# A change to a kernel

A Trainium2 kernel in raw Bass. Each change is traced through the code before it is run; then its result is given, and at the end why.

## The inputs

From the reference program:

~~~python
D_MODEL = 1024
BATCH = 1
SEQ = 256
DEPTH = 1
GRID_W = 64
NA_HEADS = 8
NA_HEAD_DIM = 64
NA_ROWS = 8
NA_COLS = 16
SWA_Q_HEADS = 8
SWA_KV_HEADS = 2
SWA_HEAD_DIM = 64
SWA_WINDOW = 128
SWA_BLOCK = 128
ROPE_THETA = 10000.0
N_EXPERTS = 32
TOP_K = 4
D_FF_EXPERT = 1024
SWIGLU_LIMIT = 7.0
SWIGLU_ALPHA = 1.702
EXPERT_BLOCK = 256
RMS_EPS = 1e-5
NA_WIDTH = NA_HEADS * NA_HEAD_DIM
SWA_Q_WIDTH = SWA_Q_HEADS * SWA_HEAD_DIM
SWA_KV_WIDTH = SWA_KV_HEADS * SWA_HEAD_DIM
IN_SIZES = (NA_WIDTH, NA_WIDTH, NA_WIDTH, SWA_Q_WIDTH, SWA_KV_WIDTH, SWA_KV_WIDTH, D_MODEL, D_MODEL)
D_IN = sum(IN_SIZES)
IN_SPLITS = tuple(int(v) for v in np.cumsum(IN_SIZES)[:-1])
kernel_name = 'hybrid_natten_swa_moe_encoder'
_drawn_inputs = setup_inputs
def setup_inputs(seed: int = 0) -> dict:
    key = jax.random.key(seed)
    ks = jax.random.split(key, 18)
    f32 = jnp.float32
    def nrm(k, shape, scale):
        return jax.random.normal(k, shape, f32) * scale
    return {
        'x': nrm(ks[0], (BATCH, SEQ, D_MODEL), 1.0),
        'norm1_g': 1.0 + nrm(ks[1], (DEPTH, D_MODEL), 0.02),
        'w_in': nrm(ks[2], (DEPTH, D_MODEL, D_IN), D_MODEL ** -0.5),
        'b_in': nrm(ks[3], (DEPTH, D_IN), 0.02),
        'na_rpb': nrm(ks[4], (DEPTH, NA_HEADS, 2 * NA_ROWS - 1, 2 * NA_COLS - 1), 0.5),
        'swa_sinks': nrm(ks[5], (DEPTH, SWA_Q_HEADS), 1.0),
        'w_up_a': nrm(ks[6], (DEPTH, NA_WIDTH, D_MODEL), NA_WIDTH ** -0.5),
        'w_up_b': nrm(ks[7], (DEPTH, SWA_Q_WIDTH, D_MODEL), SWA_Q_WIDTH ** -0.5),
        'w_out': nrm(ks[8], (DEPTH, D_MODEL, D_MODEL), D_MODEL ** -0.5),
        'norm2_g': 1.0 + nrm(ks[9], (DEPTH, D_MODEL), 0.02),
        'w_router': nrm(ks[10], (DEPTH, D_MODEL, N_EXPERTS), D_MODEL ** -0.5),
        'b_router': nrm(ks[11], (DEPTH, N_EXPERTS), 0.01),
        'w1': nrm(ks[12], (DEPTH, N_EXPERTS, D_MODEL, 2 * D_FF_EXPERT), D_MODEL ** -0.5),
        'b1': nrm(ks[13], (DEPTH, N_EXPERTS, 2 * D_FF_EXPERT), 0.02),
        'w2': nrm(ks[14], (DEPTH, N_EXPERTS, D_FF_EXPERT, D_MODEL), D_FF_EXPERT ** -0.5),
        'b2': nrm(ks[15], (DEPTH, N_EXPERTS, D_MODEL), 0.02),
        'final_g': 1.0 + nrm(ks[16], (D_MODEL,), 0.02),
    }
def setup_inputs(seed=0):
    import zlib
    import numpy as np
    out = dict(_drawn_inputs(seed))
    spreads = {}
    factors = {'swa_sinks': 64.0,
     'b1': 14.988,
     'b2': 17.365,
     'final_g': 23.39,
     'norm1_g': 3.84,
     'norm2_g': 4.646,
     'b_router': 5.13}
    for name, (base, spread) in spreads.items():
        noise = np.random.default_rng([zlib.crc32(name.encode()), seed]).standard_normal(out[name].shape)
        drawn = base * np.exp(spread * noise) if base else spread * noise
        out[name] = __import__('jax').numpy.asarray(drawn.astype(out[name].dtype))
    for name, factor in factors.items():
        out[name] = (out[name] * factor).astype(out[name].dtype)
    return out
~~~

## The kernel

This version passes the check below. Parts that the changes do not touch are left out, as marked.

~~~python
from contextlib import ExitStack
import numpy as np
import concourse.bass as bass
from concourse import mybir
F32 = mybir.dt.float32
BF16 = mybir.dt.bfloat16
I32 = mybir.dt.int32
ALU = mybir.AluOpType
ACT = mybir.ActivationFunctionType
AX = mybir.AxisListType
P = 128
D = 1024
T = 256
MT = T // P
KD = D // P
GRID_W, ROWS, NA_ROWS, NA_COLS = 64, 4, 8, 16
HEADS, DH = 8, 64
NA_W = HEADS * DH
KV_HEADS = 2
WINDOW = 128
THETA = 10000.0
E, TOPK, FF = 32, 4, 1024
LIMIT, ALPHA, EPS = 7.0, 1.702, 1e-5
D_IN = 3 * NA_W + NA_W + 2 * KV_HEADS * DH + 2 * D
SCALE = DH ** -0.5
CW = 256
SLOT_F = 2048
SLOTS = 12
N_IN = D_IN // CW
N_UP = 4
N_OUT = D // CW
PRE = N_IN + N_UP + N_OUT
PAIR_F = 2 * SLOT_F
PAIRS = SLOTS // 2
W1_CH, W2_CH = D // (2 * P), FF // (4 * P)
HELD = 10
HELD_EARLY = 6
CAP = 64
PARTS = 3
OVER = 16
OVER_MAX = T * TOPK // (CAP + 1)
NBC = E + OVER
DR = 6
RPB_W = 2 * NA_COLS - 1
# ... lines 45 to 51 stand in the diff
CONST = {}
_at = 0
for _n, _w in _W_KEPT + _W_ATTN:
    CONST[_n] = slice(_at, _at + _w)
    _at += _w
CONST_W = _at
def shape_constants():
    c = np.zeros((P, CONST_W), np.float32)
    half = DH // 2
# ... lines 61 to 78 left out
    col = i % GRID_W
    first = np.clip(col - NA_COLS // 2, 0, GRID_W - NA_COLS)[:, None]
# ... lines 81 to 85 left out
    c[:, CONST["swa_mask"]] = np.where(np.abs(k - q) <= WINDOW, 0.0, NEG).reshape(P, MT * T)
    c[:, CONST["before"]] = i[:, None] < i[None, :]
    c[:, CONST["slot"]] = i[None, :] % CAP
# ... lines 89 to 94 stand in the diff
        self.eng, self.sem, self.base, self.n = eng, sem, 0, 0
    def link(self, ins):
# ... lines 97 to 103 stand in the diff
            return ctx.enter_context(nc.sbuf_tensor(name, shape, dt))
        def sem(name):
            return ctx.enter_context(nc.semaphore(name))
        ring = sb("ring", [P, SLOTS, SLOT_F])
        cst = sb("cst", [P, KEPT_W])
        hT = sb("hT", [P, KD, T])
        h2 = hT[:].rearrange("p k t -> p (k t)").rearrange("p (m d) -> p m d", m=MT)
# ... lines 111 to 116 left out
            return arena[:, left[0] - n:left[0]]
# ... lines 118 to 133 stand in the diff
        kaT = cut(1024, 1024).rearrange("p (b t) -> p b t", t=T)
        oT = cut(2048, 2048).rearrange("p (b t) -> p b t", t=T)
        xg = cut(0, 512)
        xgT = cut(512, 512)
# ... lines 138 to 140 left out
        down_s = cut(3072, 512)
        scatT = cut(3584, 256)
        pick = cut(3840, 128).rearrange("p (m s) -> p m s", m=MT)
# ... lines 144 to 147 left out
        kraw = sb("kraw", [P, T])
# ... lines 149 to 156 left out
        b2_sb = tables[0:E, 0:D]
# ... lines 158 to 163 left out
        vec = sb("vec", [P, n_vec])
        gf_b = held[:, 0, 0:D]
        sink_b = sb("sink_b", [P, HEADS])
# ... lines 167 to 173 stand in the diff
        mx = sb("mx", [P, 2, 2])
# ... lines 175 to 181 stand in the diff
        neg_top = sb("neg_top", [P, MT])
        g_sum = sb("g_sum", [P, MT])
        above = sb("above", [P, MT, E])
        equal = sb("equal", [P, MT, E])
        nth = sb("nth", [P, MT, E])
        chosen = sb("chosen", [P, MT, E])
        place = sb("place", [P, MT, NBC])
        share = sb("share", [P, MT, NBC])
        is_exp = sb("is_exp", [PARTS * E, NBC])
        shareT, placeT = rtmp[0:E, 0, :], rtmp[0:E, 1, :]
# ... lines 192 to 194 left out
        over = sb("over", [E, OVER])
        ctrl = sb("ctrl", [1, OVER + 1], I32)
        b1_pick = sb("b1_pick", [PARTS * E, CAP], BF16)
        bank = ctx.enter_context(nc.psum_tensor("bank", [P, 8, 512], F32))
        quarter = lambda b: bank[:, b, :].rearrange("p (a t) -> p a t", t=P)
        half_ = lambda b: bank[:, b, :].rearrange("p (a t) -> p a t", t=T)
# ... lines 201 to 207 stand in the diff
        ident_landed, consts_landed, vec_landed = sem("ident_landed"), sem("consts_landed"), sem("vec_landed")
        kept_consts_landed, held_landed = sem("kept_consts_landed"), sem("held_landed")
# ... lines 210 to 212 left out
        route_landed, b1_landed, b2_landed = sem("route_landed"), sem("b1_landed"), sem("b2_landed")
        b1_split = sem("b1_split")
        landed = [sem(f"chunk_landed{n}") for n in range(SLOTS)]
        pair_landed = [sem(f"pair_landed{n}") for n in range(PAIRS)]
        chunk_used = sem("chunk_used")
        dve_step = sem("dve_step")
        pool_step = sem("pool_step")
        ones_set, ssq_act = sem("ones_set"), sem("ssq_act")
        msq_ready, rstd_ready = sem("msq_ready"), sem("rstd_ready")
        proj_read_dve, proj_read_act = sem("proj_read_dve"), sem("proj_read_act")
        masked_bias, rope_done, rope_ready = sem("masked_bias"), sem("rope_done"), sem("rope_ready")
# ... lines 224 to 231 stand in the diff
        tr_done, tr_ready, list_done, ctrl_ready = sem("tr_done"), sem("tr_ready"), sem("list_done"), sem("ctrl_ready")
        pick_ready, pick_g_ready, b1_pick_ready = sem("pick_ready"), sem("pick_g_ready"), sem("b1_pick_ready")
        xg_done, xg_ready, xgT_done, xgT_ready = sem("xg_done"), sem("xg_ready"), sem("xgT_done"), sem("xgT_ready")
# ... lines 235 to 241 stand in the diff
            if at.start < KEPT_W:
                return cst[:, at]
            return attn_cst[:, at.start - KEPT_W:at.stop - KEPT_W]
        def slot_of(chunk):
            return chunk % SLOTS
        def landings(chunk):
            return 16 * (chunk // SLOTS + 1)
# ... lines 249 to 254 left out
        BLK = W1_CH + W2_CH
# ... lines 256 to 263 left out
        LAST_PLAIN = TURN_C[-1]
# ... lines 265 to 273 stand in the diff
            return half_(BF)[:, 1, :] if (c, a) == (0, 1) else half_(c % 3)[:, a, :]
        block = ctx.enter_context(nc.Block())
        @block.sync
        def _(sp):
            for n, ks in enumerate(FIRST):
                cols = slice(ks.start * CW, ks.stop * CW)
                sp.dma_start(xT[:, ks, :], xT_in[:, ks, :]).then_inc(xT_landed[n], 16)
                sp.dma_start(ring[:, 0, cols], w_in[0][:, cols]).then_inc(first_landed[n] if n < 2 else landed[0], 16)
# ... lines 282 to 289 left out
            for n in range(1, PRE):
                if n >= SLOTS:
                    sp.wait_ge(chunk_used, n - SLOTS + 1)
                sp.dma_start(ring[:, slot_of(n), :], chunk_source(n)).then_inc(landed[slot_of(n)], 16)
                if n == 2:
                    sp.dma_start(attn_cst, consts[:, KEPT_W:]).then_inc(consts_landed, 16)
# ... lines 296 to 306 stand in the diff
                    sp.wait_ge(scores_done, UNITS)
                    for part in range(PARTS):
                        sp.dma_start(b1_raw[part * E:(part + 1) * E, :], b1[0]).then_inc(b1_landed, 16)
# ... lines 310 to 312 left out
            def load_held(first, last):
                for n in range(first, last):
                    sp.dma_start(held[:, n, :], pair_source(E - HELD + n, BLK - 1, slice(SLOT_F, PAIR_F))).then_inc(held_landed, 16)
            def load_expert(e, blk, has_held=False):
                for c in range(BLK):
                    cols = slice(0, SLOT_F if has_held and c == BLK - 1 else PAIR_F)
                    sp.wait_ge(chunk_used, used_before(blk, c))
                    sp.dma_start(pairs[:, pair_of(c), cols], pair_source(e, c, cols)).then_inc(pair_landed[c], 16)
            sp.wait_ge(o_ready, UNITS)
            load_held(0, HELD_EARLY)
# ... lines 323 to 333 stand in the diff
                load_expert(blk, blk, has_held=True)
            sp.wait_ge(chunk_used, PRE + (E - HELD + 1) * BLK)
            sp.dma_start(gf_b, bcast(final_g, 0, D)).then_inc(final_g_landed, 16)
            sp.wait_ge(ctrl_ready, 1)
# ... lines 338 to 350 left out
            sp.wait_ge(out_stored, 2 * 16 * MT)
        @block.gpsimd
        def _(pool):
            pool.memset(ones[:], 1.0).then_inc(ones_set, 1)
            pool.memset(minus_half[:], -0.5).then_inc(pool_step, 1)
            pool.wait_ge(pool_step, 1)
            def power(n, tiles, count):
                pool.wait_ge(msq_ready, count)
                pool.tensor_tensor(rstd[:, n, tiles], msq[:, n, tiles], minus_half[:, tiles], ALU.pow).then_inc(rstd_ready, 1)
# ... lines 360 to 362 left out
            for hd in range(HEADS):
                v = na_bias[:, hd, :].rearrange("p (a c) -> p a c", c=GRID_W)
# ... lines 365 to 375 stand in the diff
        def _(pe):
            def project_first():
                w = ring[:, 0, :].rearrange("p (k n) -> p k n", n=CW)
                for n, ks in enumerate(FIRST):
                    pe.wait_ge(first_landed[n] if n < 2 else landed[0], 16)
# ... lines 381 to 386 left out
                last.then_inc(chunk_used, 1)
            def sum_squares():
                pe.wait_ge(ones_set, 1)
                pe.wait_ge(sq_sum_ready, 1)
                for m in range(MT):
                    last = pe.matmul(bank[:, BQ, m:m + 1], sq_sum[:, m * P:(m + 1) * P], ones[:, 0:1], start=True, stop=True)
                last.then_inc(ssq_done, 1)
# ... lines 394 to 398 left out
            def project(c):
# ... lines 400 to 406 left out
                dst = half_(c % 3)
# ... lines 408 to 429 left out
            def scores(u):
# ... lines 431 to 437 left out
                for qt in range(MT):
                    for i in range(2):
                        rows = slice(DH * i, DH * i + DH)
# ... lines 441 to 458 left out
            def attend(u):
# ... lines 460 to 465 left out
                for kt in range(2):
                    for i in range(2):
                        col = (2 * pair + i) * DH if u < 4 else NA_W + pair // 2 * DH
# ... lines 469 to 496 left out
            for n in range(N_UP):
# ... lines 498 to 501 left out
                if n == 1:
                    pe.wait_ge(o_ready, UNITS)
                    pe.wait_ge(proj_read_act, N_IN - 2 - GATE_C)
                if n == 2:
                    pe.wait_ge(proj_read_act, N_IN - GATE_C)
                w = ring[:, slot_of(c), :].rearrange("p (k n) -> p k n", n=512)
                pe.wait_ge(landed[slot_of(c)], landings(c))
                for j in range(4):
                    for k in range(4):
# ... lines 511 to 574 stand in the diff
                        last = pe.matmul(bank[CAP * a:CAP * (a + 1), BX, :], pick[:, m, :],
                                         h2[:, m, a * 512:(a + 1) * 512], start=m == 0, stop=m == 1)
                last.then_inc(xg_done, 1)
            def turn(dst, src, n, done):
# ... lines 579 to 589 stand in the diff
                    pe.wait_ge(extra_ready, 1)
                    pe.matmul(bank[0:E, BH, 0:1], C("before")[0:E, 0:E], extra[:, 0:1],
# ... lines 592 to 598 left out
                if step == 2:
                    pe.wait_ge(tr_ready, 2)
                    for m in range(MT):
                        tok = slice(m * P, (m + 1) * P)
# ... lines 603 to 607 left out
                    pe.matmul(bank[0:1, BH, 5 * OVER:5 * OVER + 1], extra[:, 0:1], ones[0:E, 0:1],
                              start=True, stop=True).then_inc(list_done, 1)
            def scatter(closes=False):
# ... lines 611 to 617 stand in the diff
                if not closes:
                    last.then_inc(scatter_done, 1)
            parts = [(BG, 0), (BG, 1), (BU, 0), (BU, 1)]
# ... lines 621 to 628 left out
            def expert_block(b, first=False, half=None):
# ... lines 630 to 655 left out
                for f in range(FF // P):
# ... lines 657 to 662 left out
                    if f == TURN_F:
                        pe.wait_ge(xg_ready, b + 2)
# ... lines 665 to 670 left out
                    if f % 4 == 3:
                        last.then_inc(chunk_used, 1)
                if first:
                    pe.wait_ge(b2_landed, 16)
                    add_b2()
# ... lines 676 to 692 stand in the diff
            with pe.Fori(0, HELD) as i:
                expert_block(i + (E - HELD), half=i)
# ... lines 695 to 705 left out
        def _(dve):
            ch = Chain(dve, dve_step)
            def norm1():
# ... lines 709 to 721 left out
                    last = dve.tensor_scalar(diag[:, m, :], C("ident"), rstd[:, 0, m:m + 1], None, ALU.mult)
# ... lines 723 to 726 left out
                scale = kraw[:].rearrange("p (o t) -> p o t", o=1).to_broadcast([P, 2, T])
# ... lines 728 to 730 left out
            def read_projection(c):
                dve.wait_ge(chunk_used, c + 1)
                src = half_(c % 3)
                if c in (4, 5):
                    col = slice((c - 4) * CW, (c - 3) * CW)
# ... lines 736 to 816 left out
            dve.wait_ge(b1_landed, 16 * PARTS)
            mid, low = slice(E, 2 * E), slice(2 * E, 3 * E)
            ch.link(dve.tensor_copy(b1_parts, b1_raw))
            ch.link(dve.tensor_tensor(b1_raw, b1_raw, b1_parts, ALU.subtract))
            dve.tensor_copy(b1_parts[mid, :], b1_raw[mid, :])
# ... lines 822 to 827 stand in the diff
                ga, gb = gates[:, 4 * hf:4 * hf + 4, :], gates[:, KD + 4 * hf:KD + 4 * hf + 4, :]
                lifted = lambda b: bank[:, b:b + 2, :].rearrange("p b (a t) -> p (b a) t", t=T)
                dve.wait_ge(chunk_used, N_IN + 2 * hf + 1)
                dve.tensor_tensor(ga, ga, lifted(UPB[2 * hf]), ALU.mult)
# ... lines 832 to 859 stand in the diff
                last = dve.max(top8[:, m, :], logit[:, m, :])
            ch.link(last)
            dve.tensor_scalar(neg_top[:], top8[:, :, 0], -1.0, None, ALU.mult).then_inc(top_ready, 1)
# ... lines 863 to 866 left out
            for m in range(MT):
                last = dve.tensor_tensor_scan(nth[:, m, :], ones[:, 0:E], equal[:, m, :], n_gt[:, m:m + 1],
                                              ALU.mult, ALU.add)
            ch.link(last)
# ... lines 871 to 890 stand in the diff
            make_pick(bass.ds(0, 1))
            for part in range(PARTS):
                rows = slice(part * E, (part + 1) * E)
# ... lines 894 to 899 stand in the diff
            ch.link(dve.reciprocal(g_sum[:], g_sum[:]))
            inv = g_sum[:].rearrange("p (m o) -> p m o", o=1).to_broadcast([P, MT, E])
            ch.link(dve.tensor_tensor(share[:, :, 0:E], share[:, :, 0:E], inv, ALU.mult))
            def count_blocks():
# ... lines 904 to 909 left out
                dve.tensor_tensor(extra[:, 0:1], extra[:, 1:2], extra[:, 3:4], ALU.add).then_inc(extra_ready, 1)
# ... lines 911 to 913 left out
                ch.link(dve.tensor_scalar(from_j[:], C("over")[0:E, :], extra[:, 1:2], None, ALU.subtract))
# ... lines 915 to 931 left out
            def expert_block(b, first=False):
# ... lines 933 to 935 left out
                    last = dve.tensor_scalar(pick_g[:, m, :], C("slot"), place[:, m, one], share[:, m, one],
                                             ALU.is_equal, ALU.mult)
# ... lines 938 to 945 left out
                dve.wait_ge(chunk_used, b * BLK + PRE + W1_CH)
                dve.tensor_scalar(gate_s, bank[:, BG, :], LIMIT, None, ALU.min).then_inc(gate_ready, 1)
# ... lines 948 to 951 left out
                dve.tensor_tensor(hid, up_s, sig_s, ALU.mult).then_inc(hid_ready, 1)
# ... lines 953 to 958 stand in the diff
                assert ch.n == STEPS
            expert_block(0, first=True)
# ... lines 961 to 963 left out
            with dve.If(n_over > 0):
# ... lines 965 to 967 left out
                    dve.nop()
                dve.nop()
            dve.wait_ge(final_g_landed, 16)
            for m in range(MT):
                dve.wait_ge(ssq_act, 2 + m)
                dve.tensor_scalar(msq[:, 2, m:m + 1], ssq[:, 2, m:m + 1], 1.0 / D, EPS,
                                  ALU.mult, ALU.add).then_inc(msq_ready, 1)
# ... lines 975 to 981 stand in the diff
            act.dma_start(vec[:], vec_in).then_inc(vec_landed, 16)
            act.dma_start(C("ident"), consts[:, CONST["ident"]]).then_inc(ident_landed, 16)
            act.dma_start(v_bias[:, 0:NA_W], bcast(b_in, 2 * NA_W, NA_W)).then_inc(attn_small_landed, 16)
            act.dma_start(v_bias[:, NA_W:], bcast(b_in, 4 * NA_W + P, P)).then_inc(attn_small_landed, 16)
            act.dma_start(sink_b[:], bcast(swa_sinks, 0, HEADS)).then_inc(attn_small_landed, 16)
            for n, ks in enumerate(FIRST):
                act.wait_ge(xT_landed[n], 16)
                act.activation(square[:, ks, :], xT[:, ks, :], ACT.Square).then_inc(square_done, 1)
# ... lines 990 to 1013 left out
            for c in range(N_IN + 1):
# ... lines 1015 to 1021 left out
                if c == LAST_PLAIN:
# ... lines 1023 to 1043 stand in the diff
            last.then_inc(top_exp, 1)
# ... lines 1045 to 1056 stand in the diff
                               ACT.Identity).then_inc(half_placed, 1)
            def expert_block(b):
                act.wait_ge(gate_ready, b + 1)
                act.activation(sig_s, gate_s, ACT.Sigmoid, scale=ALPHA).then_inc(sigm_ready, 1)
                copy_gathered(b + 1)
# ... lines 1062 to 1068 stand in the diff
            act.wait_ge(held_landed, 16 * HELD)
            with act.Fori(0, HELD) as i:
# ... lines 1071 to 1074 left out
            with act.If(n_over > 0):
                with act.Fori(0, OVER_MAX) as j:
                    with act.If(j < n_over):
                        expert_block(j + E)
                    act.nop()
# ... lines 1080 to 1086 stand in the diff
def tiles_of(inputs):
    def rows_and_columns(w, n, width):
# ... lines 1089 to 1100 left out
    vec = np.concatenate([np.asarray(inputs[n])[0] for n in ("b_in", "norm1_g", "norm2_g")])
# ... lines 1102 to 1108 left out
def kernel(**inputs):
    import concourse.bacc as bacc
    from concourse.bass_utils import run_bass_kernel_spmd
    nc = bacc.Bacc("TRN2", target_bir_lowering=False, num_devices=1, dynamic_dma_scratch_size=1024)
# ... lines 1113 to 1119 stand in the diff
    build_block(nc, *args, out)
    r = run_bass_kernel_spmd(nc, [arrays], core_ids=[0])
    return r.results[0]["out_0"]
~~~

## The check

Each version is built for the chip and then run in the instruction-level simulator with its race detector on. The run must end, and the outputs must be finite and agree with the reference within bounds. A version can fail by a data race, a semaphore race, a deadlock, NaN or inf, wrong values, a read of memory that it has not written, or a refusal by the build. The simulator fills memory that was never written with NaN and refuses most reads of bytes that still belong to an earlier tile.

## Change 1, to the kernel above

~~~diff
--- before.py
+++ after.py
@@ -45,7 +45,7 @@
 RPB = (2 * NA_ROWS - 1) * RPB_W
 NEG = -1.0e30
 FAR = 4096.0
-_W_KEPT = [("ident", P), ("before", P), ("slot", P), ("over", OVER), ("expert", 1), ("groups", PARTS * E)]
+_W_KEPT = [("ident", P), ("before", P), ("slot", P), ("over", OVER), ("expert", 1), ("groups", PARTS * E), ("fold", E)]
 _W_ATTN = [("rot", P), ("dup", 2 * P), ("dup_rot", 2 * P), ("cos", T), ("sin", T), ("na_mask", GRID_W),
            ("swa_mask", MT * T)]
 KEPT_W, ATTN_W = (sum(w for _, w in part) for part in (_W_KEPT, _W_ATTN))
@@ -89,6 +89,7 @@
     c[:, CONST["over"]] = np.arange(OVER)[None, :]
     c[:, CONST["expert"]] = i[:, None]
     c[:, CONST["groups"]] = i[:, None] == np.arange(PARTS * E)[None, :] % E
+    c[:, CONST["fold"]] = i[:, None] % E == np.arange(E)[None, :]
     return c
 class Chain:
     def __init__(self, eng, sem):
@@ -97,7 +98,7 @@
         ins.then_inc(self.sem, 1)
         self.n += 1
         self.eng.wait_ge(self.sem, self.base + self.n)
-def build_block(nc, consts, vec_in, xT_in, x_in, norm1_g, w_in, b_in, na_rpb, swa_sinks, w_up_a, w_up_b, w_out,
+def build_block(nc, consts, vec_in, xT_in, norm1_g, w_in, b_in, na_rpb, swa_sinks, w_up_a, w_up_b, w_out,
                 norm2_g, w_router, b_router, w1, b1, w2, b2, final_g, out):
     with ExitStack() as ctx:
         def sb(name, shape, dt=F32):
@@ -118,16 +119,13 @@
         def late_buf(n):
             right[0] -= n
             return arena[:, right[0]:right[0] + n]
-        x = late_buf(MT * D).rearrange("p (m d) -> p m d", m=MT)
-        g2_b = late_buf(D)
-        UNTIL_NORM2 = 2
+        xT = late_buf(KD * T).rearrange("p (k t) -> p k t", t=T)
         wr = late_buf(KD * E).rearrange("p (k e) -> p k e", e=E)
         gates = late_buf(2 * KD * T).rearrange("p (k t) -> p k t", t=T)
-        xT = x.rearrange("p m d -> p (m d)").rearrange("p (k t) -> p k t", t=T)
         xg1 = gates[:, 0:KD, :]
         square = hT
         merged = gates[:, 0:KD, :]
-        x2T = gates[:, KD:2 * KD, :]
+        x2_sq = gates[:, KD:2 * KD, :]
         work = sb("work", [P, 4224])
         cut = lambda a, n: work[:, a:a + n]
         qaT = cut(0, 1024).rearrange("p (b t) -> p b t", t=T)
@@ -167,7 +165,6 @@
         br_b = sb("br_b", [P, E])
         ones = sb("ones", [P, P])
         minus_half = sb("minus_half", [P, MT])
-        ssq_part = sb("ssq_part", [P, N_OUT, MT])
         ssq = sb("ssq", [P, 3, MT])
         msq = sb("msq", [P, 3, MT])
         rstd = sb("rstd", [P, 3, MT])
@@ -175,7 +172,7 @@
         neg_mx = sb("neg_mx", [P, 2, 2])
         den = sb("den", [P, 2, 2])
         e_sink = sb("e_sink", [P, 2, 2])
-        logT = kraw[0:E, :]
+        logT = kraw
         logit = sb("logit", [P, MT, E])
         top8 = sb("top8", [P, MT, 8])
         n_gt = sb("n_gt", [P, MT])
@@ -201,7 +198,6 @@
         rank_done = sem("rank_done")
         xT_landed = [sem(f"xT_landed{n}") for n in range(3)]
         first_landed = [sem(f"first_chunk_landed{n}") for n in range(2)]
-        x_landed = sem("x_landed")
         xg1_ready, square_done, sq_sum_ready = sem("xg1_ready"), sem("square_done"), sem("sq_sum_ready")
         ssq_done, diag_ready, scale_done = sem("ssq_done"), sem("diag_ready"), sem("scale_done")
         hT_scaled = sem("hT_scaled")
@@ -224,8 +220,9 @@
         scores_done, max_ready, exp_ready = sem("scores_done"), sem("max_ready"), sem("exp_ready")
         prob_ready, probT_done, probT_ready = sem("prob_ready"), sem("probT_done"), sem("probT_ready")
         o_done, o_ready, sig_ready = sem("o_done"), sem("o_ready"), sem("sig_ready")
-        merged_ready, x2_ready = sem("merged_ready"), sem("x2_ready")
-        h2_ready, x2T_done, x2T_ready = sem("h2_ready"), sem("x2T_done"), sem("x2T_ready")
+        merged_ready, out_block_done = sem("merged_ready"), sem("out_block_done")
+        x2T_ready, x2_sq_ready, x2_sum_ready = sem("x2T_ready"), sem("x2_sq_ready"), sem("x2_sum_ready")
+        x2_turned, x2n_ready, wr_ready, x2_ssq_done = sem("x2_turned"), sem("x2n_ready"), sem("wr_ready"), sem("x2_ssq_done")
         logT_done, logT_ready, log_done = sem("logT_done"), sem("logT_ready"), sem("log_done")
         top_ready, top_exp, chosen_ready, count_done = sem("top_ready"), sem("top_exp"), sem("chosen_ready"), sem("count_done")
         place_ready, extra_ready, start_done = sem("place_ready"), sem("extra_ready"), sem("start_done")
@@ -235,7 +232,6 @@
         gate_ready, sigm_ready, hid_ready = sem("gate_ready"), sem("sigm_ready"), sem("hid_ready")
         hidT_done, hidT_ready = sem("hidT_done"), sem("hidT_ready")
         scatT_done, scatT_ready, down_ready, scatter_done = sem("scatT_done"), sem("scatT_ready"), sem("down_ready"), sem("scatter_done")
-        sum_started = sem("sum_started")
         y_done, out_ready, out_stored = sem("y_done"), sem("out_ready"), sem("out_stored")
         def C(name):
             at = CONST[name]
@@ -265,9 +261,10 @@
         BS, BT, BO, BK = 3, 5, 7, 3
         BF, BQ, BR = 4, 6, 7
         UPB = [4, 2, 0, 6]
-        OUTB = [2, 3, 0, 1]
+        OUTB = [2, 3, 0]
         FIRST = [slice(0, 2), slice(2, 4), slice(4, KD)]
-        BG, BU, BX, BH = 4, 5, 6, 7
+        BG, BU, BX, BH = 0, 1, 2, 3
+        BY, LOG, LOGN, SSQ, RANK = 4, 1, 2, 0, 0
         def bcast(v, at, n):
             return bass.AP(v.tensor, at, [[0, P], [1, n]])
         def projected(c, a):
@@ -296,11 +293,7 @@
                     sp.dma_start(cst[:, P:], consts[:, P:KEPT_W]).then_inc(kept_consts_landed, 16)
                 if n == 3:
                     sp.dma_start(tables[:], na_rpb).then_inc(bias_landed, 16)
-                if n == SLOTS:
-                    sp.wait_ge(hT_scaled, KD)
-                    sp.dma_start(x, x_in[0].rearrange("(m p) d -> p m d", p=P)).then_inc(x_landed, 16)
                 if n == 8:
-                    sp.dma_start(g2_b, bcast(norm2_g, 0, D)).then_inc(route_landed, 16)
                     sp.dma_start(wr[:], w_router[0].rearrange("(k p) e -> p k e", p=P)).then_inc(route_landed, 16)
                     sp.dma_start(br_b[:], bcast(b_router, 0, E)).then_inc(route_landed, 16)
                 if n == PRE - 2:
@@ -323,11 +316,8 @@
             load_expert(0, 0)
             sp.wait_ge(b1_split, 1)
             sp.dma_start(b2_sb, b2[0]).then_inc(b2_landed, 16)
-            sp.wait_ge(logT_done, 1)
-            load_held(HELD_EARLY, HELD - UNTIL_NORM2)
-            sp.wait_ge(h2_ready, MT)
-            sp.wait_ge(sum_started, 1)
-            load_held(HELD - UNTIL_NORM2, HELD)
+            sp.wait_ge(x2_ssq_done, 1)
+            load_held(HELD_EARLY, HELD)
             with sp.Fori(1, E - HELD) as blk:
                 load_expert(blk, blk)
             with sp.Fori(E - HELD, E) as blk:
@@ -365,11 +355,6 @@
                 mask = C("na_mask").rearrange("p (o c) -> p o c", o=1).to_broadcast([P, DR, GRID_W])
                 pool.tensor_tensor(v, v, mask, ALU.add).then_inc(masked_bias, 1)
             power(1, slice(0, MT), 2)
-            pool.wait_ge(route_landed, 48)
-            pool.wait_ge(rstd_ready, 2)
-            pool.tensor_tensor(h2[:, 1, :], x[:, 1, :], g2_b, ALU.mult).then_inc(pool_step, 1)
-            pool.wait_ge(pool_step, 2)
-            pool.tensor_scalar(h2[:, 1, :], h2[:, 1, :], rstd[:, 1, 1:2], None, ALU.mult).then_inc(h2_ready, 1)
             power(2, slice(0, 1), 3)
             power(2, slice(1, 2), 4)
         @block.tensor
@@ -511,64 +496,70 @@
                         last = pe.matmul(half_(UPB[n] + j // 2)[:, j % 2, :], w[:, k, j * P:(j + 1) * P],
                                          oT[:, 4 * branch + k, :], start=k == 0, stop=k == 3)
                 last.then_inc(chunk_used, 1)
-            LOG = 7
-            def router(n):
-                pe.wait_ge(x2_ready, n + 1)
-                dst = half_(4 + n % 2)
-                if n >= 2:
-                    pe.wait_ge(x2T_ready, n - 1)
-                for j in range(2):
-                    for m in range(MT):
-                        last = pe.transpose(dst[:, j, m * P:(m + 1) * P], x[:, m, n * CW + j * P:n * CW + (j + 1) * P],
-                                            C("ident"))
-                last.then_inc(x2T_done, 1)
-            def router_product(n):
-                pe.wait_ge(x2T_ready, n + 1)
-                for k in range(2 * n, 2 * n + 2):
-                    last = pe.matmul(bank[0:E, LOG, 0:T], wr[:, k, :], x2T[:, k, :], start=k == 0, stop=k == KD - 1)
-                if n == N_OUT - 1:
+            def out_block(b, ks):
+                c = N_IN + N_UP + b // 2
+                w = ring[:, slot_of(c), :].rearrange("p (k n) -> p k n", n=CW)
+                if ks[0] == 0:
+                    pe.wait_ge(landed[slot_of(c)], landings(c))
+                    if b >= 3:
+                        pe.wait_ge(x2T_ready, b - 2)
+                for k in ks:
+                    if b < 3 and k in (0, 4):
+                        pe.wait_ge(merged_ready, 2 if b == 2 else k // 4 + 1)
+                    last = pe.matmul(half_(OUTB[b % 3])[:, 0, :], w[:, k, b % 2 * P:(b % 2 + 1) * P], merged[:, k, :],
+                                     start=k == 0, stop=k == KD - 1)
+                if ks[-1] == KD - 1:
+                    last.then_inc(out_block_done, 1)
+            def turn_x2(b):
+                pe.wait_ge(x2T_ready, b + 1)
+                for m in range(MT):
+                    last = pe.matmul(bank[:, BY + 2 * m + b // 4, b % 4 * P:(b % 4 + 1) * P], xT[:, b, m * P:(m + 1) * P],
+                                     C("ident"), start=b % 4 == 0, stop=False, skip_group_check=True)
+                if b % 4 == 3:
+                    last.then_inc(x2_turned, 1)
+            def router_product(half):
+                pe.wait_ge(wr_ready, 1)
+                pe.wait_ge(x2T_ready, 4 * half + 4)
+                for g in range(4):
+                    last = pe.matmul(bank[E * g:E * (g + 1), LOG, 0:T], wr[:, 4 * half + g, :], xT[:, 4 * half + g, :],
+                                     start=half == 0, stop=half == 1)
+                if half:
                     last.then_inc(logT_done, 1)
-            pe.wait_ge(route_landed, 48)
-            for n in range(N_OUT):
-                c = N_IN + N_UP + n
-                w = ring[:, slot_of(c), :].rearrange("p (k n) -> p k n", n=CW)
-                pe.wait_ge(landed[slot_of(c)], landings(c))
-                for m in range(MT):
-                    for k in range(KD):
-                        if k in (0, 4):
-                            pe.wait_ge(merged_ready, k // 4 + 1)
-                        last = pe.matmul(half_(OUTB[n])[:, m, :], merged[:, k, m * P:(m + 1) * P], w[:, k, :],
-                                         start=k == 0, stop=k == KD - 1)
-                last.then_inc(chunk_used, 1)
-                if n:
-                    router(n - 1)
-                if n > 1:
-                    router_product(n - 2)
-            router(N_OUT - 1)
-            router_product(N_OUT - 2)
-            router_product(N_OUT - 1)
-            def start_sum(m):
-                for a in range(2):
-                    last = pe.matmul(bank[:, 2 * m + a, :], C("ident"), x[:, m, a * 512:(a + 1) * 512],
-                                     start=True, stop=False, skip_group_check=True)
-                return last
+            first, second = list(range(0, 4)), list(range(4, KD))
+            out_block(0, first)
+            out_block(1, first)
+            out_block(0, second)
+            out_block(1, second)
+            for b in range(2, KD):
+                out_block(b, first + second)
+                turn_x2(b - 2)
+                if b == 5:
+                    router_product(0)
+            turn_x2(KD - 2)
+            router_product(1)
+            turn_x2(KD - 1)
+            pe.wait_ge(x2_sum_ready, 1)
+            pe.wait_ge(x2_sq_ready, KD)
+            for m in range(MT):
+                tok = slice(m * P, (m + 1) * P)
+                pe.matmul(bank[:, SSQ, m:m + 1], x2_sq[:, 0, tok], ones[:, 0:1], start=True, stop=False)
+                last = pe.matmul(bank[:, SSQ, m:m + 1], x2_sq[:, KD - 1, tok], ones[:, 0:1], start=False, stop=True)
+            last.then_inc(x2_ssq_done, 1)
+            pe.wait_ge(kept_consts_landed, 16)
             pe.wait_ge(logT_ready, 1)
             for m in range(MT):
-                last = pe.transpose(bank[:, 6, m * E:(m + 1) * E], logT[:, m * P:(m + 1) * P], C("ident")[0:E, 0:E])
+                last = pe.matmul(bank[:, LOGN, m * E:(m + 1) * E], logT[:, m * P:(m + 1) * P], C("fold"),
+                                 start=True, stop=True)
             last.then_inc(log_done, 1)
-            start_sum(0)
             pe.wait_ge(chosen_ready, 1)
-            pe.wait_ge(ones_set, 1)
-            pe.wait_ge(kept_consts_landed, 16)
-            pe.matmul(bank[:, 5, 0:E], C("before"), chosen[:, 0, :], start=True, stop=True)
-            pe.matmul(bank[:, 5, E:2 * E], ones[:], chosen[:, 0, :], start=True, stop=False)
-            last = pe.matmul(bank[:, 5, E:2 * E], C("before"), chosen[:, 1, :], start=False, stop=True)
+            pe.matmul(bank[:, RANK, 0:E], C("before"), chosen[:, 0, :], start=True, stop=True)
+            pe.matmul(bank[:, RANK, E:2 * E], ones[:], chosen[:, 0, :], start=True, stop=False)
+            last = pe.matmul(bank[:, RANK, E:2 * E], C("before"), chosen[:, 1, :], start=False, stop=True)
             last.then_inc(rank_done, 1)
             for m in range(MT):
-                last = pe.matmul(bank[0:E, 7, 0:1], chosen[:, m, :], ones[:, 0:1],
+                last = pe.matmul(bank[0:E, BH, 0:1], chosen[:, m, :], ones[:, 0:1],
                                  start=m == 0, stop=m == 1)
             last.then_inc(count_done, 1)
-            start_sum(1).then_inc(sum_started, 1)
             def gather():
                 for m in range(MT):
                     for a in range(2):
@@ -579,11 +570,17 @@
                 for j in range(n):
                     last = pe.transpose(quarter(dst)[:, j, :], src(j), C("ident"))
                 last.then_inc(done, 1)
+            def gather_turned():
+                for k in range(KD):
+                    for m in range(MT):
+                        last = pe.matmul(quarter(BX)[:, k % 4, k // 4 * CAP:(k // 4 + 1) * CAP], h2[:, m, k * P:(k + 1) * P],
+                                         pick[:, m, :], start=m == 0, stop=m == 1)
+                last.then_inc(xgT_done, 1)
             turn_gathered = lambda: turn(BX, lambda j: xg[:, j * P:(j + 1) * P], 4, xgT_done)
             def add_b2():
                 for m in range(MT):
                     for a in range(2):
-                        pe.matmul(bank[:, 2 * m + a, :], shareT[:, m * P:(m + 1) * P], b2_sb[:, a * 512:(a + 1) * 512],
+                        pe.matmul(bank[:, BY + 2 * m + a, :], shareT[:, m * P:(m + 1) * P], b2_sb[:, a * 512:(a + 1) * 512],
                                   start=False, stop=False, skip_group_check=True)
             def list_blocks(step):
                 if step == 0:
@@ -611,7 +608,7 @@
                 for m in range(MT):
                     for a in range(2):
                         rows = slice(CAP * a, CAP * (a + 1))
-                        last = pe.matmul(bank[:, 2 * m + a, :], scatT[rows, m * P:(m + 1) * P], down_s[rows, :],
+                        last = pe.matmul(bank[:, BY + 2 * m + a, :], scatT[rows, m * P:(m + 1) * P], down_s[rows, :],
                                          start=False, stop=closes, skip_group_check=True)
                     if closes:
                         last.then_inc(y_done, 1)
@@ -676,17 +673,16 @@
             def add_b2():
                 for m in range(MT):
                     for a in range(2):
-                        pe.matmul(bank[:, 2 * m + a, :], shareT[:, m * P:(m + 1) * P], b2_sb[:, a * 512:(a + 1) * 512],
+                        pe.matmul(bank[:, BY + 2 * m + a, :], shareT[:, m * P:(m + 1) * P], b2_sb[:, a * 512:(a + 1) * 512],
                                   start=False, stop=False, skip_group_check=True)
             pe.sem_inc(scatT_done, 1)
             pe.sem_inc(scatter_done, 1)
+            pe.sem_inc(xg_done, 1)
             pe.wait_ge(pick_ready, 1)
-            pe.wait_ge(h2_ready, MT)
-            gather()
+            pe.wait_ge(x2n_ready, MT)
+            gather_turned()
             pe.wait_ge(b1_split, 1)
             add_b1(0)
-            pe.wait_ge(xg_ready, 1)
-            turn_gathered()
             expert_block(0, first=True)
             with pe.Fori(1, E - HELD) as b:
                 expert_block(b)
@@ -822,6 +818,9 @@
             ch.link(dve.tensor_copy(b1_parts[low, :], b1_raw[low, :]))
             ch.link(dve.tensor_tensor(b1_raw[low, :], b1_raw[low, :], b1_parts[low, :], ALU.subtract))
             dve.tensor_copy(b1_parts[low, :], b1_raw[low, :]).then_inc(b1_split, 1)
+            dve.wait_ge(route_landed, 32)
+            g2 = vec[:, D_IN // P + KD:D_IN // P + 2 * KD].rearrange("p (k o) -> p k o", o=1)
+            dve.tensor_tensor(wr, wr, g2.to_broadcast([P, KD, E]), ALU.mult).then_inc(wr_ready, 1)
             dve.wait_ge(sig_ready, 1)
             dve.wait_ge(proj_read_act, N_IN - GATE_C)
             for hf in range(2):
@@ -832,28 +831,23 @@
                 dve.wait_ge(chunk_used, N_IN + 2 * hf + 2)
                 ch.link(dve.tensor_tensor(gb, gb, lifted(UPB[2 * hf + 1]), ALU.mult))
                 dve.tensor_tensor(ga, ga, gb, ALU.add).then_inc(merged_ready, 1)
-            for n in range(N_OUT):
-                xs = x[:, :, n * CW:(n + 1) * CW]
-                if n == 0:
-                    dve.wait_ge(x_landed, 16)
-                dve.wait_ge(chunk_used, N_IN + N_UP + n + 1)
-                dve.tensor_tensor(xs, xs, half_(OUTB[n]), ALU.add).then_inc(x2_ready, 1)
-            dve.wait_ge(x2T_done, N_OUT)
-            dve.wait_ge(x2T_ready, N_OUT - 1)
-            for k in range(KD - 2, KD):
-                g2 = D_IN // P + KD + k
-                last = dve.tensor_scalar(x2T[:, k, :], half_(4 + (N_OUT - 1) % 2)[:, k % 2, :], vec[:, g2:g2 + 1], None, ALU.mult)
-            last.then_inc(x2T_ready, 1)
-            dve.wait_ge(ssq_act, 1)
-            ch.link(dve.tensor_reduce(ssq[:, 1, :], ssq_part[:].rearrange("p n m -> p m n"), AX.X, ALU.add))
-            dve.tensor_scalar(msq[:, 1, :], ssq[:, 1, :], 1.0 / D, EPS, ALU.mult, ALU.add).then_inc(msq_ready, 1)
-            dve.wait_ge(route_landed, 48)
+            def sum_squares(b):
+                dve.wait_ge(x2_sq_ready, b + 1)
+                return dve.tensor_tensor(x2_sq[:, 0, :], x2_sq[:, 0, :], x2_sq[:, b, :], ALU.add)
+            for b in range(KD):
+                dve.wait_ge(out_block_done, b + 1)
+                dve.tensor_tensor(xT[:, b, :], xT[:, b, :], half_(OUTB[b % 3])[:, 0, :], ALU.add).then_inc(x2T_ready, 1)
+                if 2 <= b < KD - 1:
+                    ch.link(sum_squares(b - 1))
+            sum_squares(KD - 2).then_inc(x2_sum_ready, 1)
             dve.wait_ge(logT_done, 1)
-            dve.tensor_copy(logT, bank[0:E, 7, 0:T]).then_inc(logT_ready, 1)
+            dve.tensor_copy(logT[:], bank[:, LOG, 0:T]).then_inc(logT_ready, 1)
+            dve.wait_ge(x2_ssq_done, 1)
+            dve.tensor_scalar(msq[:, 1, :], bank[:, SSQ, 0:MT], 1.0 / D, EPS, ALU.mult, ALU.add).then_inc(msq_ready, 1)
             dve.wait_ge(rstd_ready, 2)
             dve.wait_ge(log_done, 1)
             for m in range(MT):
-                last = dve.scalar_tensor_tensor(out=logit[:, m, :], in0=bank[:, 6, m * E:(m + 1) * E],
+                last = dve.scalar_tensor_tensor(out=logit[:, m, :], in0=bank[:, LOGN, m * E:(m + 1) * E],
                                                 scalar=rstd[:, 1, m:m + 1], in1=br_b[:], op0=ALU.mult, op1=ALU.add)
             ch.link(last)
             for m in range(MT):
@@ -871,20 +865,17 @@
             ch.link(dve.scalar_tensor_tensor(out=equal[:], in0=nth[:], scalar=float(TOPK), in1=equal[:],
                                              op0=ALU.is_le, op1=ALU.mult))
             dve.tensor_tensor(chosen[:], above[:], equal[:], ALU.add).then_inc(chosen_ready, 1)
-            dve.scalar_tensor_tensor(out=h2[:, 0, :], in0=x[:, 0, :], scalar=rstd[:, 1, 0:1], in1=g2_b,
-                                     op0=ALU.mult, op1=ALU.mult).then_inc(h2_ready, 1)
-            dve.memset(place[:, :, E:NBC], -1.0)
             dve.wait_ge(chosen_ready, 1)
+            ch.link(dve.tensor_scalar(place[:, :, 0:E], chosen[:], 1.0, FAR, ALU.subtract, ALU.mult))
             dve.wait_ge(rank_done, 1)
-            rank = bank[:, 5, 0:MT * E].rearrange("p (m e) -> p m e", m=MT)
-            ch.link(dve.scalar_tensor_tensor(out=place[:, :, 0:E], in0=rank, scalar=FAR, in1=chosen[:],
-                                             op0=ALU.add, op1=ALU.mult))
-            dve.tensor_scalar(place[:, :, 0:E], place[:, :, 0:E], -FAR, None, ALU.add).then_inc(place_ready, 1)
+            rank = bank[:, RANK, 0:MT * E].rearrange("p (m e) -> p m e", m=MT)
+            dve.tensor_tensor(place[:, :, 0:E], rank, place[:, :, 0:E], ALU.add).then_inc(place_ready, 1)
             dve.wait_ge(place_ready, 1)
             dve.wait_ge(kept_consts_landed, 16)
             def make_pick(col):
                 for m in range(MT):
-                    last = dve.tensor_scalar(pick[:, m, :], C("slot")[:, 0:CAP], place[:, m, col], None, ALU.is_equal)
+                    last = dve.tensor_scalar(pick[:, m, :], C("slot")[:, 0:CAP], place[:, m, col], rstd[:, 1, m:m + 1],
+                                             ALU.is_equal, ALU.mult)
                 last.then_inc(pick_ready, 1)
             def make_b1_pick(col):
                 dve.tensor_copy(b1_pick[:], is_exp[:, col].to_broadcast([PARTS * E, CAP])).then_inc(b1_pick_ready, 1)
@@ -894,6 +885,16 @@
                 last = dve.tensor_copy(is_exp[rows, 0:E], C("ident")[rows, rows])
             ch.link(last)
             make_b1_pick(bass.ds(0, 1))
+            def scale_gathered(b):
+                dve.wait_ge(xgT_done, b + 1)
+                g2 = vec[:, D_IN // P + KD:D_IN // P + 2 * KD].rearrange("p (a j) -> p j a", a=2)
+                for a in range(2):
+                    cols = lambda v: v.rearrange("p (j a s) -> p j a s", j=4, a=2)[:, :, a, :]
+                    last = dve.tensor_tensor(cols(xgT), cols(bank[:, BX, :]),
+                                             g2[:, :, a:a + 1].to_broadcast([P, 4, CAP]), ALU.mult)
+                last.then_inc(xgT_ready, 1)
+            scale_gathered(0)
+            dve.memset(place[:, :, E:NBC], -1.0)
             dve.wait_ge(top_exp, 1)
             ch.link(dve.tensor_tensor(share[:, :, 0:E], share[:, :, 0:E], chosen[:], ALU.mult))
             ch.link(dve.tensor_reduce(g_sum[:], share[:, :, 0:E], AX.X, ALU.add))
@@ -953,6 +954,7 @@
                 make_b1_pick(nxt)
                 dve.wait_ge(hidT_done, b + 1)
                 dve.tensor_copy(hidT, bank[:, BH, :]).then_inc(hidT_ready, 1)
+                scale_gathered(b + 1)
                 dve.wait_ge(chunk_used, b * BLK + PRE + BLK)
                 dve.wait_ge(scatter_done, b + 1)
                 dve.tensor_copy(down_s, bank[:, BH, :]).then_inc(down_ready, 1)
@@ -975,7 +977,7 @@
                 dve.wait_ge(rstd_ready, 3 + m)
                 for a in range(2):
                     cols = slice(a * 512, (a + 1) * 512)
-                    dve.scalar_tensor_tensor(out=h2[:, m, cols], in0=bank[:, 2 * m + a, :], scalar=rstd[:, 2, m:m + 1],
+                    dve.scalar_tensor_tensor(out=h2[:, m, cols], in0=bank[:, BY + 2 * m + a, :], scalar=rstd[:, 2, m:m + 1],
                                              in1=gf_b[:, cols], op0=ALU.mult, op1=ALU.mult).then_inc(out_ready, 1)
         @block.scalar
         def _(act):
@@ -1023,21 +1025,17 @@
                     act.wait_ge(proj_read_act, c - GATE_C)
                     n = 2 * (c - GATE_C)
                     act.activation(gates[:, 0:n, :], gates[:, 0:n, :], ACT.Sigmoid).then_inc(sig_ready, 1)
-            g2 = D_IN // P + KD
-            for n in range(N_OUT):
-                act.wait_ge(x2_ready, n + 1)
+            def copy_x2(a):
+                act.wait_ge(x2_turned, a + 1)
                 for m in range(MT):
-                    last = act.activation(h2[:, m, n * CW:(n + 1) * CW], x[:, m, n * CW:(n + 1) * CW], ACT.Square,
-                                          accum_out=ssq_part[:, n, m:m + 1])
-                if n == N_OUT - 1:
-                    last.then_inc(ssq_act, 1)
-                    break
-                act.wait_ge(x2T_done, n + 1)
-                for j in range(2):
-                    k = 2 * n + j
-                    last = act.activation(x2T[:, k, :], half_(4 + n % 2)[:, j, :], ACT.Identity,
-                                          scale=vec[:, g2 + k:g2 + k + 1])
-                last.then_inc(x2T_ready, 1)
+                    last = act.activation(h2[:, m, a * 512:(a + 1) * 512], bank[:, BY + 2 * m + a, :], ACT.Identity)
+                last.then_inc(x2n_ready, 1)
+            for b in range(KD):
+                act.wait_ge(x2T_ready, b + 1)
+                act.activation(x2_sq[:, b, :], xT[:, b, :], ACT.Square).then_inc(x2_sq_ready, 1)
+                if b == 5:
+                    copy_x2(0)
+            copy_x2(1)
             act.wait_ge(top_ready, 1)
             for m in range(MT):
                 last = act.activation(share[:, m, 0:E], logit[:, m, :], ACT.Exp, bias=neg_top[:, m:m + 1])
@@ -1045,12 +1043,8 @@
             def copy_gathered(b):
                 act.wait_ge(xg_done, b + 1)
                 act.activation(xg, bank[:, BX, :], ACT.Identity).then_inc(xg_ready, 1)
-            def copy_gatheredT(b):
-                act.wait_ge(xgT_done, b + 1)
-                act.activation(xgT, bank[:, BX, :], ACT.Identity).then_inc(xgT_ready, 1)
             act.sem_inc(scatT_ready, 1)
-            copy_gathered(0)
-            copy_gatheredT(0)
+            act.sem_inc(xg_ready, 1)
             def place_held(i):
                 act.wait_ge(chunk_used, (i + (E - HELD)) * BLK + PRE)
                 act.activation(pairs[:, pair_of(BLK - 1), SLOT_F:], held[:, bass.ds(i, 1), :].rearrange("p s n -> p (s n)"),
@@ -1062,7 +1056,6 @@
                 act.wait_ge(scatT_done, b + 2)
                 act.wait_ge(scatter_done, b + 1)
                 act.activation(scatT, bank[:, BU, 0:T], ACT.Identity).then_inc(scatT_ready, 1)
-                copy_gatheredT(b + 1)
             expert_block(0)
             with act.Fori(1, E - HELD) as b:
                 expert_block(b)
@@ -1080,7 +1073,7 @@
                 act.nop()
             for m in range(MT):
                 act.wait_ge(y_done, m + 1)
-                act.activation(h2[:, m, :], bank[:, 2 * m:2 * m + 2, :].rearrange("p b n -> p (b n)"), ACT.Square,
+                act.activation(h2[:, m, :], bank[:, BY + 2 * m:BY + 2 * m + 2, :].rearrange("p b n -> p (b n)"), ACT.Square,
                                accum_out=ssq[:, 2, m:m + 1]).then_inc(ssq_act, 1)
 _INS = ["x", "norm1_g", "w_in", "b_in", "na_rpb", "swa_sinks", "w_up_a", "w_up_b", "w_out", "norm2_g",
         "w_router", "b_router", "w1", "b1", "w2", "b2", "final_g"]
@@ -1113,7 +1106,7 @@
     arrays, args = {}, []
     tiled = tiles_of(inputs)
     for name, a in [("consts", shape_constants())] + [(n, np.ascontiguousarray(tiled[n] if n in tiled else inputs[n]))
-                                                           for n in ["vec", "xT"] + _INS]:
+                                                           for n in ["vec", "xT"] + _INS[1:]]:
         arrays[f"in_{name}"] = a
         args.append(nc.dram_tensor(f"in_{name}", a.shape, mybir.dt.from_np(a.dtype), kind="ExternalInput").ap())
     out = nc.dram_tensor("out_0", (1, T, D), F32, kind="ExternalOutput").ap()
~~~

### Trace

1. The diff, in its order.
- Constants: `fold` (E columns) joins `_W_KEPT`, so KEPT_W grows by 32 floats; `x_in` leaves the signature and the argument list.
- Arena: `x` and `g2_b` go, `xT` (2048 floats) keeps its own place, and `x2_sq` replaces `x2T` on gates[8:16].
- `ssq_part` goes; `logT` becomes all of `kraw`.
- Semaphores: `x_landed`, `x2_ready`, `h2_ready`, `x2T_done` and `sum_started` go. `out_block_done`, `x2_sq_ready`, `x2_sum_ready`, `x2_turned`, `x2n_ready`, `wr_ready` and `x2_ssq_done` come.
- Banks: OUTB [2,3,0]; BG,BU,BX,BH = 0,1,2,3; BY=4; LOG 1, LOGN 2, SSQ 0, RANK 0.
- SP: two loads go; the last held slots wait on `x2_ssq_done`.
- Pool: its half of h2 goes.
- PE: `out_block`, `turn_x2`, four-group router, fold, transposed gather, sums in 4..7.
- DVE: wr scaled by g2, transposed residual, sums of squares, new `place`, `pick` times rstd, `scale_gathered`.
- ACT: squares into `x2_sq`, `copy_x2`, `xgT` copy removed.

2. Arena. Ten held slots of 2048 floats make 20480. If the late buffers end at the arena's right edge with held, they now take 2048+256+4096=6400 floats, from 14080. Slot 5 ends at 12288, so the early loads miss them. Slots 6..9 wait for `x2_ssq_done`. PE has then passed all eight turns, both router products and the merged reads, and the wait on `x2_sq_ready` 8 covers ACT's reads of xT. MATMULs complete in program order by the Trainium skill's "TensorE: Matmul & The Clock Gate". The allocator lines are left out, but the late buffers only shrink.

3. Output banks. b=0 uses bank 2 and b=1 bank 3 after `merged_ready` 1, which follows the reads of banks 4,5 and 2,3. b=2 uses bank 0 and waits for `merged_ready` 2, after banks 0,1 and 6,7 are read. b=3 returns to bank 2 and waits for `x2T_ready` 1; b=7 returns to bank 3 and waits for 5, which covers block 4. These reuses are ordered.

4. Turned sums. `turn_x2(0)` writes banks 4 and 6 after `out_block(2)`, hence after `merged_ready` 2. `start=b % 4 == 0` clears the bank's bits once; b=1..3 write other columns with clear bits and overwrite, as the Trainium skill's "PSUM" page describes. b=4..7 do the same in banks 5 and 7. `copy_x2(0)` reads 4 and 6 after `x2_turned` 1 while PE goes on in 5 and 7. Later adds follow `pe.wait_ge(x2n_ready, MT)`.

5. Do ACT, DVE and PE block one another here? At b=5 ACT squares, then waits for `x2_turned` 1, given by `turn_x2(3)` after `out_block(5)`. That block needs only `x2T_ready` 3. DVE at b=6 calls `sum_squares(5)` and needs `x2_sq_ready` 6, which ACT gives before its copy. `wr_ready` is given by DVE before the merge. The call after the loop sums block 6, and PE adds blocks 0 and 7. No cycle.

6. Router. Group g writes partitions 32g..32g+31 of bank 1, a separate quadrant, with start on half 0 and stop on half 1. The fold matrix sums partitions with equal i % 32, giving [tok, e] in bank 2. Bank 2's last output block (b=6) was read before `logT_ready`. SSQ and RANK use bank 0; block 5 was read by then, and the SSQ read precedes `chosen_ready`. `fold` is in kept constants, and PE waits for `kept_consts_landed` before it.

7. Removed waits and increments. The old output loop ended each chunk with `last.then_inc(chunk_used, 1)`, four times. The new `out_block` ends with only `last.then_inc(out_block_done, 1)`. Is `chunk_used` raised for chunks 21..24 elsewhere? No added line increments it. Every increment outside the diff is as it was.

8. The count. D_IN is 1536+512+256+2048=4352, so N_IN=17, N_UP=4, N_OUT=4 and PRE=25. The old count is confirmed by DVE's removed wait `chunk_used, N_IN + N_UP + n + 1`: at n=0 it wanted 22, the first output chunk's increment, and at n=3 it wanted 25. The new count after the up projections is 21 and stays 21 through all eight output blocks. PRE is unchanged.

9. Does the preamble load stall? At n=24 SP waits for `chunk_used` 24-12+1=13, which 21 meets. All weights up to chunk 24 land, so routing runs on.

10. Expert loads. `load_expert(0, 0)` waits for `used_before(0, c)`, whose body is left out, so which pair stops first is not readable. It need not be known.

11. Expert 0 on DVE. The printed wait is `dve.wait_ge(chunk_used, b * BLK + PRE + W1_CH)`, with W1_CH=1024/256=4 and W2_CH=1024/512=2, so BLK=6. At b=0 it asks for 29. Suppose every load lands. PE's four W1 increments bring 21 to 25. The remaining two come from the down projection, `if f % 4 == 3: last.then_inc(chunk_used, 1)`, for at most 27 in the whole block. So 29 is never met within expert 0.

12. Could PE run ahead into expert 1 and supply the missing four? The down projection consumes the hidden values, which need `hid_ready`, given by DVE after this very wait. DVE issues no `gate_ready`, so ACT gives no `sigm_ready` and no hid exists. `hidT_ready` is also a later DVE instruction. PE stops at 25 or earlier and DVE waits for 29: nothing can advance either.

13. Gather. `gather_turned` fills bank 2 at column (k%4)*128+(k//4)*64, and `scale_gathered` multiplies by g2[a*4+j], the same index k. The preset increments on `xg_done` and `xg_ready` replace gather 0 there, so b+2 remains the wait for block b's next gather. `place` becomes rank for chosen and rank-4096 for others, which never equals a slot below 64. These close.

14. Does a missing increment also open a race? It only makes `chunk_used` waits later, so no slot is overwritten early. xT is reused after norm1; the lines that scale it are partly left out, but a wrong value there would show in final values, which the run does not reach. The new PSUM reuses in steps 3, 4 and 6 are ordered.

15. Weighing. The one certain fault is the loss of four `chunk_used` increments while every expert wait still counts from PRE=25. It stops expert 0 on every schedule, before any output. No race, illegal operand or unwritten read was found ahead of it. The forecast is a hang.

Verdict before the run: it deadlocks (chance of passing: 3 in 100).

### Result

The version deadlocked.

~~~text
DeadlockException: Deadlock detected!
simulate(): machine quiescent with 23 timeline(s) still parked — deadlock:
  core 0 I-1189: parked on SemWait { wait: SyncWait { sync_type: semaphore, id: 197, ant_name: Some("hid_ready"), wait_mode: sem_ge_imm, wait_value: Some(1), wait_reg: None }, receive_overhead_ns: 29 }
  core 0 I-1928: parked on SemWait { wait: SyncWait { sync_type: semaphore, id: 144, ant_name: Some("chunk_used"), wait_mode: sem_ge_imm, wait_value: Some(29), wait_reg: None }, receive_overhead_ns: 7 }
  core 0 I-2258: parked on SemWait { wait: SyncWait { sync_type: semaphore, id: 195, ant_name: Some("gate_ready"), wait_mode: sem_ge_imm, wait_value: Some(1), wait_reg: None }, receive_overhead_ns: 8 }
[cut]
~~~

## Trying a fix

Steps 7 to 12 found it: `out_block` raises `chunk_used` for none of the four output chunks. I-1928 is parked on `chunk_used` 29, I-1189 on `hid_ready` 1 and I-2258 on `gate_ready` 1; the other parked timelines are cut. Four increments must return, one per completed pair of blocks.

~~~diff
--- before.py
+++ after.py
@@ -510,5 +510,5 @@
                                      start=k == 0, stop=k == KD - 1)
                 if ks[-1] == KD - 1:
-                    last.then_inc(out_block_done, 1)
+                    last.then_inc(chunk_used if b % 2 else out_block_done, 1)
             def turn_x2(b):
                 pe.wait_ge(x2T_ready, b + 1)
@@ -836,5 +836,8 @@
                 return dve.tensor_tensor(x2_sq[:, 0, :], x2_sq[:, 0, :], x2_sq[:, b, :], ALU.add)
             for b in range(KD):
-                dve.wait_ge(out_block_done, b + 1)
+                if b % 2:
+                    dve.wait_ge(chunk_used, N_IN + N_UP + b // 2 + 1)
+                else:
+                    dve.wait_ge(out_block_done, b // 2 + 1)
                 dve.tensor_tensor(xT[:, b, :], xT[:, b, :], half_(OUTB[b % 3])[:, 0, :], ALU.add).then_inc(x2T_ready, 1)
                 if 2 <= b < KD - 1:
~~~

Each odd block ends the reads of its chunk, so `chunk_used` reaches 22 to 25 and expert 0 can reach 29. The even blocks count 1 to 4 on `out_block_done`, and DVE waits on the matching semaphore, so every residual add stays ordered. Each matmul keeps one increment, and both counts rise in PE order. The remaining risk is a fault in the expert loops or in the final values, which the hang hid; it is moderate. Chance of passing: 80 in 100.

The patched version deadlocked.

~~~text
DeadlockException: Deadlock detected!
simulate(): machine quiescent with 9 timeline(s) still parked — deadlock:
  The program has branches, so an instruction said to be still to come may never run.
  Core 0: DVE is stuck at I-2119 (TensorScalarPtr, kernel.py:978): ssq_act (Sem148) is 2 and must be >= 3. Everything found on this core that adds to it has run; ACT I-2356 (Activation, kernel.py:1079) is the last in program order.
  Core 0: SP is stuck at I-347 (DMACopy, kernel.py:339): out_ready (Sem205) is 2 and must be >= 3. DVE I-2121 (TensorScalarPtr, kernel.py:983) would add 1, but comes 1 instruction after I-2119, where DVE is stuck; 1 more instruction would add to it.
[cut]
~~~

### A second try, on top of the first

The first cause was right and its fault is gone: the run now passes the expert loops, and a fault hidden behind it shows. DVE is stuck at I-2119, where `ssq_act` is 2 and must be at least 3; SP's wait for `out_ready` 3 follows from that. The message is cut after these two. The change removed the old output loop's `last.then_inc(ssq_act, 1)` and its waiter `dve.wait_ge(ssq_act, 1)`, since PE now forms the norm2 sums. Only the two final Square activations still raise `ssq_act`, to 1 and 2. DVE kept `dve.wait_ge(ssq_act, 2 + m)`, which asks for 2 and 3. The base must drop by one. Restoring an increment would signal nothing that is computed now. The other final counts stand: `msq_ready` 3 and 4, and `rstd_ready` 3 and 4, still follow one norm1 and one norm2 increment.

~~~diff
--- before.py
+++ after.py
@@ -975,5 +975,5 @@
             dve.wait_ge(final_g_landed, 16)
             for m in range(MT):
-                dve.wait_ge(ssq_act, 2 + m)
+                dve.wait_ge(ssq_act, 1 + m)
                 dve.tensor_scalar(msq[:, 2, m:m + 1], ssq[:, 2, m:m + 1], 1.0 / D, EPS,
                                   ALU.mult, ALU.add).then_inc(msq_ready, 1)
~~~

The wait for 1 follows the square of the first token tile and the wait for 2 the second, so DVE reads each `ssq` column after its write and overwrites that half of `h2` only after ACT's scratch write there. Both increments come from ACT in order. `out_ready` can then reach 4 and the stores can end. The values have not yet been compared, so a wrong result could still show; the printed gather, fold and scale indices agree. Chance of passing: 90 in 100.

The patched version passed the check.

The run confirms both counts: `chunk_used` reaches what the experts wait for, `ssq_act` the last norm, and the outputs agree; the patched version was not run on a chip. The patch cures both faults with no added order and gives up no part of the change. Counting `msq_ready` and `rstd_ready`, the second try took the norm1 increments from left-out lines; the end of the run bears them out.

## Why change 1 failed

The rule comes from the code: a threshold must be reachable by the increments that can run before it. Before the change the old output loops kept both counts level: PE's gave one `chunk_used` increment per chunk, and ACT's gave one `ssq_act` increment after its last squares.

For `chunk_used`, PRE counts the output chunks, so each must be released once, after its second block. The odd block does that, and since PE's matmuls complete in order it also covers the even block's reads.

For `ssq_act`, the norm2 sum is now formed on PE and announced by `x2_ssq_done`. Its ACT increment and the DVE wait for it went together, so each later threshold has to fall by one: `1 + m` asks for 1 and 2, the two increments that remain.

Either unsatisfiable wait would hang a chip as well; the Trainium skill's "Debugging Trainium Hangs" names such waits as a cause (not run).

The trace in hindsight. The forecast was right. Steps 7, 8, 11 and 12 decided it, and the first message bears them out.

Step 15 is false in "The one certain fault". The removed norm2 code also held `last.then_inc(ssq_act, 1)`, while `dve.wait_ge(ssq_act, 2 + m)` stayed, which was a second certain hang, met later. The first try mended the count that the trace had found and stopped at this one. Both lines stood in print from the start, the first in the diff and the second in the kernel's listing, and the patched version waits for `1 + m`.

Step 10 left `used_before` open, and step 2 rested on an arena layout that is left out. Step 11 took the four W1 increments from left-out lines; the original kernel's balance supports them, and so does the run after the first try, which got through the expert loops.

To carry over. When a change replaces a loop or block that increments cumulative semaphores, list each removed increment and recompute every later threshold on that semaphore, through to the end of the kernel. Go on after the first mismatch: here both `chunk_used` and `ssq_act` had lost increments.
